# A change to a kernel

A Trainium2 kernel in raw Bass. Each change is traced through the code before it is run; then its result is given, and at the end why.

## The inputs

From the reference program:

~~~python
D_MODEL = 1024
BATCH = 1
SEQ = 512
DEPTH = 1
CTX_LEN = 256
GRID_W = 64
EPS = 1e-6
ATT_HEADS = 8
ATT_KV_HEADS = 2
ATT_GROUP = ATT_HEADS // ATT_KV_HEADS
HEAD_DIM = 128
ROPE_PAIRS_PER_AXIS = HEAD_DIM // 4
ROPE_THETA = 10000.0
Q_BLOCK = 128
GLA_HEADS = 4
GLA_DK = 64
GLA_DV = 128
GLA_RANK = 16
GLA_TAU = 16.0
GLA_CHUNK = 64
HY_WIDTH = 512
HY_ORDER = 2
HY_BANDS = 16
HY_EMB = 1 + 2 * HY_BANDS
HY_FFN = 64
HY_DECAY_SLOW = -math.log(1e-2) / 1.5
HY_DECAY_FAST = -math.log(1e-2) / 0.3
N_EXPERTS = 16
N_GROUPS = 4
EXPERTS_PER_GROUP = N_EXPERTS // N_GROUPS
TOP_K = 2
D_EXPERT = 512
N_BRANCH = 3
ATT_Q_W = ATT_HEADS * HEAD_DIM
ATT_KV_W = ATT_KV_HEADS * HEAD_DIM
GLA_K_W = GLA_HEADS * GLA_DK
GLA_V_W = GLA_HEADS * GLA_DV
KV_SPLITS = (ATT_KV_W, ATT_KV_W, GLA_K_W, GLA_V_W, 2 * GLA_RANK)
REST_SPLITS = (ATT_Q_W, GLA_K_W, GLA_V_W, 3 * HY_WIDTH, N_BRANCH * D_MODEL)
N_KV_COLS = sum(KV_SPLITS)
N_IN = N_KV_COLS + sum(REST_SPLITS)
N_MEM = 256
MEM_HEADS = 4
def setup_inputs(seed=0):
    out = dict(first_inputs(seed))
    for name, value in second_inputs(seed + 1).items():
        if name != "x":
            out[name + "_2"] = value
    return out
def setup_inputs(seed=0):
    import zlib
    import numpy as np
    out = dict(_drawn_inputs(seed))
    spreads = {}
    factors = {'ctx': 2.738,
     'q_norm_g': 6.952,
     'k_norm_g': 6.95,
     'gla_ba': 8.0,
     'gla_norm_g': 3.5,
     'hy_conv_b': 3.591,
     'hy_pos_b1': 7.25,
     'hy_sin_freq': 6.853,
     'hy_pos_b2': 8.0,
     'hy_decay': 3.036,
     'g_mix_2': 3.203,
     'b_gate_2': 25.126,
     'conv_b_2': 3.497,
     'b_rg_a_2': 57.53,
     'b_rg_x_2': 54.757,
     'rel_bias_2': 8.0,
     'g_mem_2': 8.0,
     'g_mlp_2': 4.635}
    for name, (base, spread) in spreads.items():
        noise = np.random.default_rng([zlib.crc32(name.encode()), seed]).standard_normal(out[name].shape)
        drawn = base * np.exp(spread * noise) if base else spread * noise
        out[name] = jnp.asarray(drawn.astype(out[name].dtype))
    for name, factor in factors.items():
        out[name] = (out[name] * factor).astype(out[name].dtype)
    return out
~~~

## The kernel

This version passes the check below. Parts that the changes do not touch are left out, as marked.

~~~python
from contextlib import ExitStack, contextmanager
import numpy as np
import concourse.bass as bass
from concourse import mybir
from concourse.alu_op_type import AluOpType as ALU
F32 = mybir.dt.float32
F32R = mybir.dt.float32r
ACT = mybir.ActivationFunctionType
AX = mybir.AxisListType
P = 128
D = 1024
KD = D // P
S = 512
NCTX = 256
ST = S // P
CT = NCTX // P
EPS = 1e-6
HALF = 512
RING = 6
# ... lines 20 to 38 left out
class Ring:
# ... lines 40 to 47 left out
    def add_matrix(self, name, w, c0, c1):
        rows = w.shape[0]
# ... lines 50 to 54 left out
    def first(self, name):
        return [n for n, _ in self.plan].index(name)
# ... lines 57 to 62 left out
    def issue_until(self, sp, n):
        for k in range(self.issued, min(n, len(self.plan))):
            if k >= RING:
                sp.wait_ge(self.used, k - RING + 1)
            sp.dma_start(self.view(k), self.plan[k][1]).then_inc(self.arrived[k % RING], 16)
        self.issued = max(self.issued, min(n, len(self.plan)))
class Core:
    def __init__(self, nc, ctx, T):
        self.nc, self.T = nc, T
        self.ring = Ring(nc, ctx)
# ... lines 73 to 75 left out
        self.ident = ctx.enter_context(nc.sbuf_tensor("ident", [P, P], F32))
        self.ones = ctx.enter_context(nc.sbuf_tensor("ones", [P, P], F32))
        self.mods = ctx.enter_context(nc.sbuf_tensor("mods", [P, 96], F32))
        self.ps = ctx.enter_context(nc.psum_tensor("ps", [P, 8, 512], F32))
        self.router = ctx.enter_context(nc.sbuf_tensor("router", [P, (KD + 1) * NEXP + 2 * P], F32))
        self.banks = [[ctx.enter_context(nc.semaphore(f"sig{b}_{i}")) for i in range(NSIG)] for b in range(2)]
        self.loaded = ctx.enter_context(nc.semaphore("loaded"))
        self.load_base = 0
        self.stage = 0
    def loads(self, k):
        return self.load_base + 16 * k
    def signals(self, n):
        self.stage += 1
        self.idle = self.banks[(self.stage + 1) % 2]
        return self.banks[self.stage % 2][:n]
# ... lines 91 to 95 left out
    def region(self, low, high, dtype=F32):
        self.regions += 1
        kind = self.rounded if dtype == F32R else self.plain
        with self.nc.sbuf_tensor(f"region{self.regions}", [P, (high - low) * 256], dtype) as mem:
# ... lines 100 to 109 left out
    def at(self, kb, *dims):
        return self.find(self.plain, kb, dims)
# ... lines 112 to 123 left out
def accumulate(pe, out, pairs):
    for n, (l, r) in enumerate(pairs):
        last = pe.matmul(out, l, r, start=(n == 0), stop=(n == len(pairs) - 1))
    return last
# ... lines 128 to 130 left out
        ins = pe.matmul(out, w[:, k % 4, col:col + m], x[:, k, tokens], start=(k == 0), stop=(k == KD - 1))
    return ins
def split_products(pe, out, triples, before=None):
# ... lines 134 to 140 left out
def arrived(K, pe, n, count=2):
    for k in range(n, n + count):
        pe.wait_ge(K.ring.arrived[k % RING], K.ring.arrival(k))
def release(K, pe, count=2):
# ... lines 145 to 155 left out
def mod_stage(K):
    r, T = K.ring, K.T
    act_ready, rows_copied, turned, modded, loaded, ident_in, inputs_in = K.signals(7)
    n0 = r.first("mod")
    GROUPS, BODY = 12, 3
    sc, rows = K.sc, K.at(64, BODY, HALF)[0:2]
    cols = K.ps[:, 0, 0:96]
    w = T["w_mod"].rearrange("(h t p) c -> h p t c", h=2, p=P)
    with K.nc.Block() as block:
        @block.sync
        def _(sp):
            sp.dma_start(K.vecs[:, :], T["vecs"]).then_inc(loaded, 16)
            r.issue_until(sp, 1)
            sp.dma_start(K.ident[:, :], T["k_ident"]).then_inc(ident_in, 16)
            r.issue_until(sp, RING)
            with sp.Fori(1, GROUPS // BODY) as i:
                for s in range(RING):
                    sp.wait_ge(r.used, i * RING + (n0 + s + 1 - RING))
# ... lines 174 to 179 left out
            for dst, src in router_loads(K):
                sp.dma_start(dst, src).then_inc(inputs_in, 16)
# ... lines 182 to 184 left out
        def _(act):
# ... lines 186 to 189 left out
            with act.Fori(0, GROUPS // BODY) as i:
                for g in range(BODY):
                    act.wait_ge(r.used, i * RING + (n0 + 2 * g + 2))
                    act.activation(rows[:, g, :], K.ps[0:2, 1 + g, :], ACT.Copy).then_inc(rows_copied, 1)
        @block.tensor
        def _(pe):
            pe.wait_ge(act_ready, 2)
            pe.wait_ge(ident_in, 16)
            with pe.Fori(0, GROUPS // BODY) as i:
                def turn(g):
# ... lines 200 to 203 left out
                    ins.then_inc(turned, 1)
# ... lines 205 to 218 left out
        def _(dve):
# ... lines 220 to 222 left out
            dve.wait_ge(turned, GROUPS)
# ... lines 224 to 235 left out
def mod_col(K, part, t, b=0):
    o = 2 * (part * KD + t) + b
    return K.mods[:, o:o + 1]
def norm_stage(K, items, tmp, store=None):
    sq_done, stored, mean_done, rec_done, rstd_done, scaled, shifted, sq_used = K.signals(8)
    sq = K.at(tmp, 4, S)
    rec, rstd = K.at(tmp + 8, S), K.at(tmp + 10, S)
    with K.nc.Block() as block:
        @block.sync
        def _(sp):
            K.start(sp)
            if store is not None:
                for t in range(KD):
                    sp.wait_ge(scaled, t + 1)
                    sp.dma_start(store[t * P:(t + 1) * P, :], items[0][2][:, t, :]).then_inc(stored, 16)
                sp.wait_ge(stored, 16 * KD)
        @block.scalar
        def _(act):
            for j, (x, n, out, gain, shift) in enumerate(items):
# ... lines 255 to 261 left out
                if shift is not None:
                    for t in range(KD):
                        act.wait_ge(scaled, j * KD + t + 1)
                        act.activation(out[:, t, :], out[:, t, :], ACT.Identity, bias=shift(t)).then_inc(shifted, 1)
# ... lines 266 to 291 left out
def qk_stage(K):
# ... lines 293 to 306 left out
    with K.nc.Block() as block:
# ... lines 308 to 317 left out
        def _(pe):
            def raw(j):
# ... lines 320 to 324 left out
                project(K, pe, n, col, P, x, slice(0, ntok), K.ps[:, j % 3, 0:ntok]).then_inc(raw_done, 1)
                if n != n0 and col == 3 * P:
                    release(K, pe)
            def values():
                for t in range(ST + CT):
                    x, o = (K.hT, t * P) if t < ST else (K.hcT, (t - ST) * P)
                    if t >= 2:
                        pe.wait_ge(v_copied, t - 1)
                    accumulate(pe, K.ps[:, 5 + t % 2, 0:256],
                               [(x[:, k, o:o + P], r.view(n0 + k // 4)[:, k % 4, 256:512]) for k in range(KD)])\
                        .then_inc(v_done, 1)
                release(K, pe)
# ... lines 337 to 343 left out
            def swapped(j):
                if items[j][5]:
# ... lines 346 to 348 left out
                    else:
                        pe.wait_ge(K.loaded, K.loads(3))
# ... lines 351 to 361 left out
        def _(act):
            def copy_v(t):
                act.wait_ge(v_done, t + 1)
                act.activation(K.v[:, t, :], K.ps[:, 5 + t % 2, 0:256], ACT.Copy).then_inc(v_copied, 1)
# ... lines 366 to 383 left out
        def _(dve):
# ... lines 385 to 401 left out
            def rotate(j):
                rotary, dest = items[j][5:7]
                if rotary:
                    q = rope_no[j]
                    dve.wait_ge(qn_done, j + 1)
                    dve.wait_ge(K.loaded, K.loads(3))
                    dve.tensor_tensor(t1[:, q % 2, :], qn[:, j % 2, :], cos, ALU.mult).then_inc(t1_done, 1)
                    dve.wait_ge(swap_done, q + 1)
                    dve.tensor_tensor(t2[:, q % 2, :], K.ps[:, 4, :], sin, ALU.mult).then_inc(t2_done, 1)
                    dve.wait_ge(t1_done, q + 1)
                    dve.wait_ge(t2_done, q + 1)
                    dve.tensor_tensor(dest, t1[:, q % 2, :], t2[:, q % 2, :], ALU.add).then_inc(out_done, 1)
            for j in range(NI + 1):
                if j < NI:
                    invert(j)
                    norm(j)
                if j >= 1:
                    rotate(j - 1)
            dve.wait_ge(out_done, rope_no[NI])
    K.load_base = K.loads(3)
def items_stage(K, items, issue=None, beside=None, banks=(0, 1, 2, 3)):
    r = K.ring
    mm_done, act_out, dve_out, *others = K.signals(9)
    count = {"act": 0, "dve": 0}
    emptied = []
    for it in items:
        count[it["eng"]] += 1
        emptied.append((act_out if it["eng"] == "act" else dve_out, count[it["eng"]]))
    NB = len(banks)
    beside = beside(K, others, emptied) if beside else {"loads": 0}
    def work(name, eng, j):
        step = beside.get(name, {}).get(j)
        if step:
            step(eng)
    with K.nc.Block() as block:
        if "pool" in beside:
            @block.gpsimd
            def _(pool):
                beside["pool"](pool)
# ... lines 441 to 450 stand in the diff
                for n in it.get("first", ()):
                    arrived(K, pe, n, 1)
                if j >= NB:
                    pe.wait_ge(*emptied[j - NB])
                it["mm"](pe, K.ps[:, banks[j % NB], :]).then_inc(mm_done, 1)
                if it.get("rel"):
                    release(K, pe, it["rel"])
                work("pe", pe, j)
        @block.scalar
        def _(act):
            for j, it in enumerate(items):
                if it["eng"] == "act":
                    act.wait_ge(mm_done, j + 1)
                    it["out"](act, K.ps[:, banks[j % NB], :]).then_inc(act_out, 1)
                work("act", act, j)
        @block.vector
        def _(dve):
            for j, it in enumerate(items):
                if it["eng"] == "dve":
                    dve.wait_ge(mm_done, j + 1)
                    it["out"](dve, K.ps[:, banks[j % NB], :]).then_inc(dve_out, 1)
                work("dve", dve, j)
    K.load_base = K.loads(beside["loads"])
def channel_item(K, n, col, m, x, ntok, dest, eng="act", func=ACT.Copy, first=(), rel=0, pairs=None, **kw):
    def mm(pe, bank):
        if pairs is not None:
            return accumulate(pe, bank[0:m, 0:ntok], pairs)
        return project(K, pe, n, col, m, x, slice(0, ntok), bank[0:m, 0:ntok])
    def out(e, bank):
        if eng == "act":
            return e.activation(dest, bank[0:m, 0:ntok], func, **kw)
        return e.tensor_copy(dest, bank[0:m, 0:ntok])
    return {"first": first, "mm": mm, "rel": rel, "eng": eng, "out": out}
def token_item(K, n, c0, c1, x, tok, dest, eng="act", func=ACT.Copy, first=(), rel=0, **kw):
    def mm(pe, bank):
        return accumulate(pe, bank[:, 0:c1 - c0],
                          [(x[:, k, tok], K.ring.view(n + k // 4)[:, k % 4, c0:c1]) for k in range(KD)])
    def out(e, bank):
        if eng == "act":
            return e.activation(dest, bank[:, 0:c1 - c0], func, **kw)
        return e.tensor_copy(dest, bank[:, 0:c1 - c0])
    return {"first": first, "mm": mm, "rel": rel, "eng": eng, "out": out}
def gla_project_stage(K):
    r = K.ring
    n = r.first("gk")
    items = []
    for t in range(2):
        items.append(channel_item(K, n, t * P, P, K.hT, S, K.gk[:, t, 0:S], first=(n, n + 1) if t == 0 else ()))
# ... lines 499 to 501 left out
    for d in range(2):
        items.append(channel_item(K, n, 16 * d, 16, K.hT, S, K.ga[d][0:16, 0:S], first=(n, n + 1) if d == 0 else ()))
# ... lines 504 to 506 left out
    for t in range(2):
        items.append(channel_item(K, n, t * P, P, K.hT, S, K.gq[:, t, :], func=ACT.Copy, scale=0.125,
                                  first=(n, n + 1) if t == 0 else (), rel=2 if t == 1 else 0))
    n += 2
    for t in range(6):
        x, o = (K.hT, t * P) if t < ST else (K.hcT, (t - ST) * P)
        items.append(token_item(K, n, 0, 512, x, slice(o, o + P), K.gv[:, t, :], eng=("act", "dve")[t % 2],
                                first=(n, n + 1) if t == 0 else (), rel=2 if t == 5 else 0))
    n += 2
    for t in range(ST):
        items.append(token_item(K, n, 0, 512, K.hT, slice(t * P, t * P + P), K.og[:, t, :], func=ACT.Silu,
                                first=(n, n + 1) if t == 0 else (), rel=2 if t == 3 else 0))
    items_stage(K, items, issue=n + 2, beside=gla_decay_work, banks=(0, 1, 2))
def gla_decay_work(K, signals, emptied):
    T = K.T
    L = S + NCTX
    *chains, z_done, kend_done, turned, copied = signals
# ... lines 524 to 532 left out
    def decays(pe, pair):
        if pair == 0:
            pe.wait_ge(K.loaded, K.loads(2))
            for j in (6, 7):
                pe.wait_ge(*emptied[j])
        else:
            pe.wait_ge(copied, 2)
        for u in (pair, pair + 1):
            w = wa2[:, u // 2, u % 2 * P:(u % 2 + 1) * P]
            bank = 3 + 2 * (u % 2)
            pe.matmul(K.ps[:, bank, :], w, K.ga[u // 2][0:16, 0:S], start=True, stop=True)
            pe.matmul(K.ps[:, bank + 1, 0:NCTX], w, K.ga[u // 2][0:16, S:L], start=True, stop=True).then_inc(z_done, 1)
    def turn(pe, pair):
        for u in (pair, pair + 1):
# ... lines 547 to 550 left out
            ins.then_inc(turned, 1)
# ... lines 552 to 554 left out
    A, B, C, E, F, X = zip(*scratch)
# ... lines 556 to 568 left out
    def copy(act, pair):
        for u in (pair, pair + 1):
            act.wait_ge(turned, u + 1)
            act.activation(K.kend[:, :, u, :], z_of(u).rearrange("p (t c) -> p t c", c=P), ACT.Copy)\
                .then_inc(copied, 1)
    def last(act):
# ... lines 575 to 577 left out
        act.activation(K.tot[:, :, :], K.tot[:, :, :], ACT.Exp, scale=1 / 16).then_inc(copied, 1)
        act.wait_ge(copied, 5)
# ... lines 580 to 582 left out
    def sums(dve, u):
        d, (A, B, C, E, F, X) = u // 2, scratch[u % 2]
        step(dve, u, 3, lambda: dve.tensor_scalar(B, z_of(u), K.vec("gla_ba", u), 0.0, ALU.add, ALU.min))
        step(dve, u, 4, lambda: dve.tensor_tensor(C, B, A, ALU.subtract))
        step(dve, u, 5, lambda: dve.tensor_tensor_scan(E, mask, C, 0.0, ALU.mult, ALU.add))
        dve.wait_ge(chains[u % 2], u // 2 * STEPS + 6)
        dve.tensor_copy(K.tot[:, u, 0:8], E[:, 0:S].rearrange("p (c t) -> p c t", t=64)[:, :, 63])\
            .then_inc(kend_done, 1)
        dve.tensor_copy(K.tot[:, u, 8:9], E[:, L - 1:L]).then_inc(kend_done, 1)
        n = kd[0] = kd[0] + 2
        dve.wait_ge(kend_done, n)
        tl, tc = K.tot[:, u, 0:8].unsqueeze(2).broadcast_to([P, 8, 64]), K.tot[:, u, 8:9].broadcast_to([P, NCTX])
        if d == 1:
            dve.tensor_tensor(E, C, E, ALU.subtract).then_inc(kend_done, 1)
            dve.wait_ge(kend_done, n + 1)
            dve.tensor_tensor(c64(E), c64(E), tl, ALU.add).then_inc(kend_done, 1)
            dve.tensor_tensor(E[:, S:L], E[:, S:L], tc, ALU.add).then_inc(kend_done, 1)
            dve.wait_ge(kend_done, n + 3)
            kd[0] = n + 3
        dve.tensor_tensor(c64(F), tl, c64(E), ALU.subtract).then_inc(kend_done, 1)
        kd[0] += 1
        dve.wait_ge(kend_done, kd[0])
        step(dve, u, 6, lambda: dve.tensor_tensor(F[:, S:L], tc, E[:, S:L], ALU.subtract))
    def scale(dve, u):
        p, (A, B, C, E, F, X) = u % 2, scratch[u % 2]
        step(dve, u, 10, lambda: dve.tensor_tensor(K.qdec[:, u, :], K.gq[:, p, :], A[:, 0:S], ALU.mult))
        step(dve, u, 11, lambda: dve.tensor_tensor(K.kinv[:, u, :], K.gk[:, p, 0:S], B[:, 0:S], ALU.mult))
        if u >= 2:
            dve.wait_ge(turned, u - 1)
        step(dve, u, 12, lambda: dve.tensor_tensor(X, K.gk[:, p, :], F, ALU.mult))
    def both(f, pair):
        def run(dve):
            if f is sums and pair == 0:
                dve.wait_ge(K.loaded, K.loads(2))
# ... lines 617 to 632 left out
def gla_chunk_stage(K):
    T = K.T
    (cs_done, st_done, att_done, masked, o_done, sq_done, mean_done, rec_done, rstd_done, y_done, turned,
     copied, init_done) = K.signals(13)
# ... lines 637 to 642 left out
    stats = K.at(49, 3, 16)
    states = K.states
    with K.nc.Block() as block:
# ... lines 646 to 655 left out
        def _(pe):
            for u in range(4):
# ... lines 658 to 661 left out
                for h in range(2):
                    rows = slice(64 * h, 64 * h + 64)
# ... lines 664 to 671 left out
            def scores(a):
                t, h = a // 4, a % 4
                rows, toks = slice(64 * (h % 2), 64 * (h % 2) + 64), slice(t * P, (t + 1) * P)
# ... lines 675 to 683 left out
            def outputs(a):
                t, h = a // 4, a % 4
                rows, toks = slice(64 * (h % 2), 64 * (h % 2) + 64), slice(t * P, (t + 1) * P)
# ... lines 687 to 700 left out
                ins.then_inc(o_done, 1)
# ... lines 702 to 706 left out
            for a in range(16):
                t, h = a // 4, a % 4
                if h == 0:
                    pe.wait_ge(y_done, a + 4)
                    if t >= 2:
                        pe.wait_ge(copied, t - 1)
                ins = pe.transpose(K.ps[:, 4 + t % 2, h * P:(h + 1) * P], K.og[:, t, h * P:(h + 1) * P], K.ident[:, :])
                if h == 3:
                    ins.then_inc(turned, 1)
        @block.scalar
        def _(act):
            for a in range(16):
                act.wait_ge(o_done, a + 1)
# ... lines 720 to 769 left out
    K.load_base = K.loads(2)
def attention_stage(K, heads, nk, scores, values, dest, scale, tmp):
    s_done, max_done, bias_done, exp_done, rec_done, normed, turned, copied, o_done, o_copied = K.signals(10)
    NB, NJ = heads * ST, nk // P
    Pb = K.at(tmp, 3, nk)
    PT = K.at(tmp + 3 * nk / 256, 2, NJ, S)
    st = K.at(tmp + 3 * nk / 256 + 2 * NJ * 2, 4, NB)
    with K.nc.Block() as block:
# ... lines 778 to 810 left out
        def _(act):
            for a in range(NB + 3):
                if a < NB:
# ... lines 814 to 816 left out
                    act.activation(Pb[:, a % 3, :], sbank(a), ACT.Exp, bias=st[:, 1, a:a + 1], scale=scale,
                                   accum_out=st[:, 2, a:a + 1]).then_inc(exp_done, 1)
# ... lines 819 to 941 left out
    K.load_base = K.loads(4)
class HiddenLayers:
    F = 64
    def __init__(self, K, signals):
        self.K, F = K, self.F
        self.mm_done, self.chain, self.sin_done = signals
# ... lines 948 to 952 left out
        for dst, src in ((self.pos, T["k_pos"]), (self.w1, T["hy_pos_w1"]), (self.w2, T["hy_pos_w2"]),
                         (self.cols, T["hy_cols"])):
            pool.dma_start(dst, src).then_inc(self.K.loaded, 16)
    def pe(self, pe, layer):
        K = self.K
# ... lines 958 to 964 left out
        K, a, b, c, cols, chain = self.K, self.a, self.b, self.c, self.cols, self.chain
# ... lines 966 to 1139 left out
    K.load_base = K.loads(4)
# ... lines 1141 to 1150 left out
def merge_stage(K, name, branches, parts, mT, tmp, bias=None, gate=None):
# ... lines 1152 to 1162 left out
    def part(i, lo):
# ... lines 1164 to 1171 left out
    with K.nc.Block() as block:
# ... lines 1173 to 1199 left out
        def _(pe):
            def count(sem):
                pe.matmul(K.ps[:, 7, 511:512], K.ones[:, :], K.ones[:, 0:1], start=True, stop=True).then_inc(sem, 1)
            for i in range(NI):
                y, kt = branches[i % 3]
# ... lines 1205 to 1261 left out
        def _(dve):
# ... lines 1263 to 1266 left out
            sums = 0
# ... lines 1268 to 1438 left out
    at = {key: c for c, key in enumerate(order)}
# ... lines 1440 to 1593 left out
def moe_overflow_stage(K):
# ... lines 1595 to 1601 left out
    def part(s):
# ... lines 1603 to 1608 left out
    with K.nc.Block() as block:
        @block.sync
        def _(sp):
            K.start(sp)
            def body(i):
                e = sp.value_load(K.over_list[0:1, bass.ds(i, 1)], min_val=0, max_val=NEXP - 1)
                sp.wait_ge(freed, i + 1)
                for s in range(6):
                    h = slice((s % 2) * HALF, (s % 2 + 1) * HALF)
                    src = (wg, wg, wu, wu)[s][bass.ds(e, 1), h, :] if s < 4 else wd[bass.ds(e, 1), :, h]
                    sp.dma_start(part(s), src.rearrange("o (t p) c -> p (o t) c", p=P)).then_inc(came, 16)
                sp.dma_start(row, K.gate_rows[bass.ds(e, 1), :].broadcast_to([P, S])).then_inc(came, 16)
# ... lines 1621 to 1670 left out
def lru_weights_stage(K):
    T = K.T
    zeroed, chain, exp_done, stored = K.signals(4)
# ... lines 1674 to 1676 left out
    with K.nc.Block() as block:
        @block.sync
        def _(sp):
            K.start(sp)
            sp.wait_ge(zeroed, 1)
            for m, name in enumerate(("w_rg_a_2", "w_rg_x_2")):
                for h in range(2):
                    blocks = T[name].rearrange("(t h) i j -> h i t j", h=2)[h]
                    sp.dma_start(K.rg[64 * h:64 * h + 64, m, :, 64 * h:64 * h + 64], blocks).then_inc(stored, 16)
            sp.wait_ge(stored, 64)
        @block.scalar
        def _(act):
            act.wait_ge(chain, 1)
            act.activation(e, e, ACT.Exp).then_inc(exp_done, 1)
        @block.vector
        def _(dve):
# ... lines 1693 to 1700 left out
            dve.wait_ge(exp_done, 1)
# ... lines 1702 to 1712 left out
def lru_stage(K):
# ... lines 1714 to 1719 left out
    with K.nc.Block() as block:
# ... lines 1721 to 1725 left out
        def _(pe):
            for t in range(LT + 1):
                if t < LT:
# ... lines 1729 to 1733 left out
                    project(K, pe, n, (t % 4) * P, P, K.hT, slice(0, S), K.ps[:, t % 2, :]).then_inc(x_done, 1)
                    if t >= 2:
                        pe.wait_ge(gelu_done, t - 1)
                    project(K, pe, n + 2, (t % 4) * P, P, K.hT, slice(0, S), K.ps[:, 4 + t % 2, :]).then_inc(g_done, 1)
# ... lines 1738 to 1748 left out
            for c in range(4):
# ... lines 1750 to 1753 left out
                project(K, pe, nq, c * P, P, K.hT, slice(0, S), K.ps[:, qm_banks[c], :]).then_inc(qm_done, 1)
            release(K, pe)
        @block.scalar
        def _(act):
            for t in range(LT + 1):
# ... lines 1759 to 1764 left out
                if t >= 1:
# ... lines 1766 to 1775 left out
                    act.activation(aa[:, b, :], rr[:, b, :], ACT.Exp, scale=K.lru_rate[:, u:u + 1])\
                        .then_inc(exp_done, 1)
# ... lines 1778 to 1781 left out
            for c in range(4):
                act.wait_ge(qm_done, c + 1)
                act.activation(K.qm[:, c, :], K.ps[:, qm_banks[c], :], ACT.Copy).then_inc(qm_out, 1)
            act.wait_ge(qm_out, 4)
        @block.vector
        def _(dve):
            for t in range(LT + 1):
# ... lines 1789 to 1795 left out
                if t >= 1:
# ... lines 1797 to 1809 left out
                    dve.wait_ge(exp_done, u + 1)
# ... lines 1811 to 1816 left out
                    dve.tensor_tensor(K.ylruT[:, u, :], th[:, b, :], ge[:, b, :], ALU.mult).then_inc(y_done, 1)
            dve.wait_ge(y_done, LT)
def memory_project_stage(K):
    n = K.ring.first("mem")
    items = [channel_item(K, n, t * P, P, K.memT, NCTX, K.kmT[:, t, :], eng=("act", "dve")[t % 2],
                          first=(n, n + 1) if t == 0 else (), rel=2 if t == 3 else 0) for t in range(4)]
    n += 2
    items += [token_item(K, n, 0, 512, K.memT, slice(t * P, t * P + P), K.vm[:, t, :], eng=("act", "dve")[t],
                         first=(n, n + 1) if t == 0 else (), rel=2 if t == 1 else 0) for t in range(2)]
    items_stage(K, items, issue=n + 2)
def group_tokens(v, g, j):
    return v[:, j * P:(j + 1) * P] if g == 0 else v.rearrange("p (l r) -> p r l", r=4)[:, j, :]
def dilated_project_stage(K):
    n0 = K.ring.first("qkv")
    items = []
    for c in range(12):
        n = n0 + 2 * (c // 4)
        dest = K.qd[:, c, :] if c < 6 else K.kd[:, c - 6, :]
        items.append(channel_item(K, n, (c % 4) * P, P, K.hT, S, dest, eng="act" if c < 6 else "dve",
                                  first=(n, n + 1) if c % 4 == 0 else (), rel=2 if c % 4 == 3 else 0,
                                  **({"scale": 0.125} if c < 6 else {})))
    for g in range(3):
        n = n0 + 6 + 2 * (g // 2)
        for j in range(4):
            c0 = 256 * (g % 2)
            def mm(pe, bank, g=g, j=j, n=n, c0=c0):
                return accumulate(pe, bank[:, 0:256],
                                  [(group_tokens(K.hT[:, k, :], g, j), K.ring.view(n + k // 4)[:, k % 4, c0:c0 + 256])
                                   for k in range(KD)])
            dest = K.vd[:, g * 4 + j, :]
            items.append({"first": (n, n + 1) if (g != 1 and j == 0) else (), "mm": mm,
                          "rel": 2 if (g > 0 and j == 3) else 0, "eng": "act" if j % 2 else "dve",
                          "out": (lambda e, bank, dest=dest: e.activation(dest, bank[:, 0:256], ACT.Copy)) if j % 2 else
                                 (lambda e, bank, dest=dest: e.tensor_copy(dest, bank[:, 0:256]))})
    items_stage(K, items, issue=n0 + 10, beside=bias_work)
NU = 384
# ... lines 1853 to 1860 stand in the diff
            pool.dma_start(dst, src).then_inc(K.loaded, 16)
        pool.wait_ge(K.loaded, K.loads(5))
    def sp(sp):
# ... lines 1864 to 1875 stand in the diff
            pe.matmul(K.ps[0:4, 4 + g, 0:NU], table[:, 4 * g:4 * g + 4], hot[:, g, :], start=True, stop=True)\
                .then_inc(mm_done, 1)
    def dve(dve):
        dve.wait_ge(K.loaded, K.loads(5))
# ... lines 1880 to 1905 stand in the diff
            K.start(sp)
# ... lines 1907 to 1952 stand in the diff
            pe.wait_ge(chain, 11)
            for i in range(6):
                if i >= 2:
                    pe.wait_ge(part, i - 1)
                pe.matmul(K.ps[:, i % 2, :], K.pick[:, (i % 2) * P:(i % 2 + 1) * P], drow[:, i // 2, :], start=True,
# ... lines 1958 to 1985 stand in the diff
                act.wait_ge(chain, 2 + g + 1)
                act.activation(mrow[:, g, :], mrow[:, g, :], ACT.Exp).then_inc(e_done, 1)
# ... lines 1988 to 2013 stand in the diff
            dve.tensor_tensor(m, m, mrow[:, 2, :], ALU.max).then_inc(chain, 1)
            dve.wait_ge(chain, 2)
            for g in range(3):
                dve.tensor_tensor(mrow[:, g, :], mrow[:, g, :], m, ALU.subtract).then_inc(chain, 1)
            t0 = tmp[0:4, 0, :]
            for g in range(3):
                dve.wait_ge(e_done, g + 1)
                dve.wait_ge(chain, 5 if g == 0 else 5 + g)
                if g == 0:
                    dve.tensor_tensor(m, drow[:, 0, :], mrow[:, 0, :], ALU.mult).then_inc(chain, 1)
                else:
                    dve.tensor_tensor(drow[:, g, :], drow[:, g, :], mrow[:, g, :], ALU.mult).then_inc(chain, 1)
            dve.wait_ge(chain, 8)
            dve.tensor_tensor(t0, drow[:, 1, :], drow[:, 2, :], ALU.add).then_inc(summed, 1)
            dve.wait_ge(summed, 1)
            dve.tensor_tensor(m, m, t0, ALU.add).then_inc(summed, 1)
            dve.wait_ge(summed, 2)
            dve.reciprocal(m, m).then_inc(summed, 1)
            dve.wait_ge(summed, 3)
            for g in range(3):
                dve.tensor_tensor(drow[:, g, :], mrow[:, g, :], m, ALU.mult).then_inc(chain, 1)
            dve.wait_ge(o_copied, 12)
            for i in range(6):
                g, pr = i // 2, i % 2
                dve.wait_ge(bc_done, i + 1)
                dest = K.odT[:, pr, :]
                dve.tensor_tensor(dest if g == 0 else tmp[:, pr, :], K.ps[:, i % 2, :], num[:, i, :], ALU.mult)\
                    .then_inc(part, 1)
                dve.wait_ge(part, i + 1)
                if g:
                    dve.tensor_tensor(dest, dest, tmp[:, pr, :], ALU.add).then_inc(summed, 1)
                    dve.wait_ge(summed, 3 + i - 1)
def memory_attention_stage(K):
    attention_stage(K, 4, NCTX, lambda h, i: [(slice(0, NCTX), K.qm[:, h, i * P:(i + 1) * P], K.kmT[:, h, :])],
                    lambda h, j: K.vm[:, j, h * P:(h + 1) * P], lambda h: K.omT[:, h, :], P ** -0.5, 116)
def mlp_stage(K):
    r, T = K.ring, K.T
    (h_hi_done, h_lo_done, w_hi_done, spent, up_done, relu_done, prod_done, hid_hi_done, hid_done, down_done,
     x_added) = K.signals(11)
    n0 = r.first("mlp")
    UNITS, CH, FT = 8, 4, 4
    BODY = 3
# ... lines 2056 to 2061 left out
    def raw(c):
        return r.slots[(n0 + c) % RING]
    def part(c, lo):
# ... lines 2065 to 2067 left out
    with K.nc.Block() as block:
        @block.sync
        def _(sp):
            K.start(sp)
            with sp.Fori(0, LOOPS) as i:
                for k in range(BC):
                    c = k + RING
                    u, s = i * BODY + c // CH, c % CH
                    sp.wait_ge(r.used, i * BC + (n0 + c - RING + 1))
                    src = (win[s * HALF:(s + 1) * HALF, bass.ds(u * HALF, HALF)] if s < 2 else
                           wout[bass.ds(u * HALF, HALF), (s - 2) * HALF:(s - 1) * HALF])
                    sp.dma_start(raw(c).rearrange("p (t c) -> p t c", c=HALF), src.rearrange("(t p) c -> p t c", p=P))\
                        .then_inc(r.arrived[(n0 + c) % RING], 16)
            r.issued = n0 + RING + LOOPS * BC
            r.issue_until(sp, n0 + UNITS * CH + RING)
        @block.gpsimd
        def _(pool):
            def rest(c, i):
                pool.wait_ge(w_hi_done, i * BC + c + 1)
                pool.tensor_tensor(flat(part(c, 1)), raw(c)[:, :], flat(part(c, 0)).bitcast(F32), ALU.subtract)\
# ... lines 2088 to 2133 left out
        def _(act):
            def high(c, i):
                n = n0 + c
                act.wait_ge(r.arrived[n % RING], i * 32 + r.arrival(n))
                if c >= CH:
                    act.wait_ge(spent, i * BC + c - CH + 1)
                act.activation(flat(part(c, 0)), raw(c)[:, :], ACT.Copy).then_inc(w_hi_done, 1)
# ... lines 2141 to 2147 left out
            for k in range(KD):
                if k == 4:
                    high(1, 0)
                act.activation(h_hi[:, k, :], K.hT[:, k, :], ACT.Copy).then_inc(h_hi_done, 1)
# ... lines 2152 to 2197 left out
def host_constants():
# ... lines 2199 to 2219 left out
    first = np.ones(P, f32)
    first[0] = 0.0
# ... lines 2222 to 2239 left out
    for g, (dil, each) in enumerate(((1, 1), (4, 1), (4, 4))):
        for j in range(NU):
            off = 255 - j
# ... lines 2243 to 2283 left out
def build(nc, T, out, upto=99, debug=None):
    with ExitStack() as ctx:
        K = Core(nc, ctx, T)
        K.out = out
        K.sc = ctx.enter_context(nc.sbuf_tensor("silu_c", [P, KD, 2], F32))
        g = ctx.enter_context(nc.sbuf_tensor("gains", [P, 24], F32))
        K.gain1, K.gain1c, K.gain2 = g[:, 0:8], g[:, 8:16], g[:, 16:24]
        K.tot = ctx.enter_context(nc.sbuf_tensor("chunk_decay", [P, 4, 9], F32))
        K.over_list = ctx.enter_context(nc.sbuf_tensor("overflow_list", [1, NEXP + 1], mybir.dt.int32))
        K.gate_rows = nc.dram_tensor("gate_rows", (NEXP, S), F32).ap()
        plan_block1(K)
        K.bias_rows = nc.dram_tensor("bias_rows", (3, 4, NU), F32).ap()
# ... lines 2296 to 2373 left out
    K.ylruT, K.odT, K.omT = K.at(32, 6, S), K.at(44, 2, S), K.at(48, 4, S)
    K.rg = K.at(120, 2, 6, P)
    K.qd, K.kd, K.vd, K.qm = K.at(56, 6, S), K.at(68, 6, S), K.at(80, 12, 256), K.at(92, 4, S)
    K.kmT, K.vm = K.at(100, 4, NCTX), K.at(104, 2, 512)
    K.hank0, K.hank1, K.hank2 = K.at(108, 4, 256), K.at(112, 4, P), K.at(114, 4, P)
    K.memT = K.at(56, KD, NCTX)
    K.lru_rate, K.flip, K.pick = K.at(151.5, 6), K.at(151, P), K.at(150, 256)[0:4]
# ... lines 2381 to 2391 left out
def merge2_stages(K):
    return [
        lambda: merge_stage(K, "merge2", [(K.ylruT, 6), (K.odT, 2), (K.omT, 4)], 56, K.at(120, KD, S), 136,
                            bias="b_gate_2"),
# ... lines 2396 to 2402 left out
    K.hcT = K.at(32, KD, NCTX)
    K.yattT, K.yglaT = K.at(40, 8, S), K.at(56, 4, S)
    K.gq, K.gv, K.gk, K.og = K.at(64, 2, S), K.at(72, 6, 512), K.at(84, 2, 768), K.at(90, 4, 512)
    K.ga = [K.at(60, 768), K.at(68, 768)]
    K.qdec, K.kinv, K.kend, K.states = K.at(100, 4, S), K.at(108, 4, S), K.at(116, 6, 4, P), K.at(128, 4, 9, P)
    K.kT, K.v, K.qT = K.at(72, 2, S + NCTX), K.at(78, 6, 256), K.at(84, 8, S)
    K.yhyT, K.x2T, K.x1, K.z = (K.at(64 + 8 * i, 4, S) for i in range(4))
    K.Rf, K.If, K.edge, K.hid = K.at(128, 4, S), K.at(136, 4, S), K.at(144, S), K.at(146, S)[0:64]
# ... lines 2411 to 2430 left out
    K.h_hi, K.h_lo = K.rounded_at(32, ST, D), K.rounded_at(48, ST, D)
    K.gates, K.place, K.slot_no = K.at(150, 64), K.at(150.25, 64 + GE), router_views(K)[3]
# ... lines 2433 to 2446 left out
~~~

## The check

Each version is built for the chip and then run in the instruction-level simulator with its race detector on. The run must end, and the outputs must be finite and agree with the reference within bounds. A version can fail by a data race, a semaphore race, a deadlock, NaN or inf, wrong values, a read of memory that it has not written, or a refusal by the build. The simulator fills memory that was never written with NaN and refuses most reads of bytes that still belong to an earlier tile. The race detector takes semaphore waits and drains, with what follows from them, as order. Queue order serves between TensorE's matmuls and transposes, except in the row-tile case below; on another engine it does not order a compute instruction's write after an earlier compute instruction's read, whatever the distance. It also counts as data races, when nothing orders them, two engines on one PSUM bank and 32-partition quadrant, reads included; two matmuls from different row tiles of one tiling mode into one bank and quadrant; and two Pool instructions in which different Q7 cores both read or both write the same 16 partitions, the cores being counted from each operand's start partition. A wait on an engine's compute instruction covers its earlier compute instructions. Most reads of SBUF or PSUM bytes last written under another tensor's name are refused, padding included.

## Change 1, to the kernel above

~~~diff
--- before.py
+++ after.py
@@ -441,10 +441,11 @@
         @block.sync
         def _(sp):
             K.start(sp)
+            if "sp" in beside:
+                r.issue_until(sp, beside["issue"])
+                beside["sp"](sp)
             if issue is not None:
                 r.issue_until(sp, issue + RING)
-            if "sp" in beside:
-                beside["sp"](sp)
         @block.tensor
         def _(pe):
             for j, it in enumerate(items):
@@ -1853,8 +1854,9 @@
 def bias_work(K, signals, emptied):
     T = K.T
     table, hot, neg, u = K.at(116, 12)[0:32], K.at(117, 3, NU)[0:32], K.at(122, 3, NU)[0:4], K.at(127, 3, NU)[0:4]
-    mm_done, added, stored, read = signals[:4]
+    mm_done, added, stored, read, flipped = signals[:5]
     rows = K.bias_rows
+    hanks = [K.hank0[:, 0:2, :], K.hank0[:, 2:4, :], K.hank1, K.hank2]
     def pool(pool):
         for dst, src in ((table, T["rel_bias_2"]), (hot, T["k_bucket"]), (neg, T["k_neg"]),
                          (K.flip, T["k_flip"]), (K.pick, T["k_pick"])):
@@ -1864,12 +1866,10 @@
         sp.wait_ge(added, 3)
         sp.dma_start(rows.rearrange("g h n -> h g n"), u).then_inc(stored, 16)
         sp.wait_ge(stored, 16)
-        n = 0
         for h in range(4):
             for dst, off, c in ((K.hank0, 0, 256), (K.hank1, 4 * NU + P, P), (K.hank2, 8 * NU + P, P)):
-                sp.dma_start(dst[:, h, :], bass.AP(rows.tensor, off + h * NU, [[1, P], [1, c]])).then_inc(read, 16)
-                n += 16
-        sp.wait_ge(read, n)
+                sp.dma_start(dst[:, 2 * (h % 2) + h // 2, :], bass.AP(rows.tensor, off + h * NU, [[1, P], [1, c]]))\
+                    .then_inc(read, 16)
     def pe(pe):
         pe.wait_ge(K.loaded, K.loads(5))
         for g in range(3):
@@ -1880,26 +1880,50 @@
         for g in range(3):
             dve.wait_ge(mm_done, g + 1)
             dve.tensor_tensor(u[:, g, :], K.ps[0:4, 4 + g, 0:NU], neg[:, g, :], ALU.add).then_inc(added, 1)
-    return {"loads": 5, "pool": pool, "sp": sp, "pe": {4: pe}, "dve": {4: dve}}
+    def flip(pe):
+        pe.wait_ge(added, 3)
+        pe.wait_ge(read, 16 * 12)
+        for i, t in enumerate(hanks):
+            if i == 3:
+                pe.wait_ge(flipped, 1)
+            pe.matmul(K.ps[:, 4 + i % 3, :], K.flip, t.rearrange("p h n -> p (h n)"), start=True, stop=True)\
+                .then_inc(mm_done, 1)
+    def keep(dve):
+        for i, t in enumerate(hanks):
+            dve.wait_ge(mm_done, 3 + i + 1)
+            dve.tensor_copy(t.rearrange("p h n -> p (h n)"), K.ps[:, 4 + i % 3, :]).then_inc(flipped, 1)
+        dve.wait_ge(flipped, 4)
+    return {"loads": 5, "pool": pool, "sp": sp, "issue": K.ring.first("qkv") + 2 + RING, "pe": {4: pe, 17: flip}, "dve": {4: dve, 17: keep}}
 def dilated_attention_stage(K):
-    (s_done, max_done, neg_done, exp_done, turned, copied, o_done, o_copied, st_turned, st_copied, chain, e_done,
-     bc_done, part, summed) = K.signals(15)
-    units = [(g, j, h) for g in range(3) for j in range(4) for h in range(4)]
-    NUNIT = len(units)
-    Pb, PT = K.at(116, 3, 256), K.at(119, 2, 2, P)
-    stats = K.at(121, 3, NUNIT)
+    (s_done, biased, neg_done, exp_done, turned, copied, o_done, o_copied, st_copied, chain, e_done,
+     bc_done, part, summed) = K.signals(14)
+    batches = [(g, j) for g in range(3) for j in range(4)]
+    NB, HEADS = len(batches), 4
+    blocks = [2 if g == 0 and j else 1 for g, j in batches]
+    first_block = [sum(blocks[:b]) for b in range(NB + 1)]
+    Pb, PT = K.at(44, 3, 1024), K.at(116, 3, 512)
+    stats = K.at(148, 3, NB * HEADS)
     num = K.at(122, 6, S)
     mrow, drow = K.at(134, 3, S)[0:4], K.at(140, 3, S)[0:4]
     m, tmp = K.at(146, S)[0:4], K.at(116, 2, S)
     def keys(g, j):
         return ([j - 1, j] if j else [0]) if g == 0 else [j]
-    def hank(g, j, h):
-        return (K.hank0[:, h, 0:256] if j else K.hank0[:, h, P:256]) if g == 0 else (K.hank1, K.hank2)[g - 1][:, h, :]
+    def bias(b):
+        g, j = batches[b]
+        t = (K.hank0, K.hank1, K.hank2)[g]
+        return (t if j else t[:, :, P:256]) if g == 0 else t
     def key_view(g, j, rows, c):
         v = K.kd[rows, c, :]
         return v[:, (j - 1) * P:(j + 1) * P] if g == 0 and j else group_tokens(v, g, j)
     def spread(v, g, j):
         return group_tokens(v, g, j)
+    def at(h):
+        return 2 * (h % 2) + h // 2
+    def probs(b):
+        n = P * blocks[b]
+        return Pb[:, b % 3, 0:HEADS * n].rearrange("p (a k) -> p a k", k=n)
+    def sums(b, i):
+        return stats[:, i, b * HEADS:(b + 1) * HEADS].rearrange("p (r a) -> p a r", a=2)
     with K.nc.Block() as block:
         @block.sync
         def _(sp):
@@ -1907,46 +1931,49 @@
         @block.tensor
         def _(pe):
             def scores(b):
-                g, j, h = units[b]
-                c, rows = g * 2 + h // 2, slice(64 * (h % 2), 64 * (h % 2) + 64)
-                nk = P * len(keys(g, j))
+                g, j = batches[b]
+                n = P * blocks[b]
                 if b >= 2:
-                    pe.wait_ge(exp_done, b - 1)
-                out = K.ps[:, b % 2, 0:nk]
-                pe.matmul(out, K.flip, hank(g, j, h), start=True, stop=False)
-                pe.matmul(out, group_tokens(K.qd[rows, c, :], g, j), key_view(g, j, rows, c), start=False, stop=True)\
-                    .then_inc(s_done, 1)
+                    pe.wait_ge(biased, b - 1)
+                for h in range(HEADS):
+                    c, rows = g * 2 + h // 2, slice(64 * (h % 2), 64 * (h % 2) + 64)
+                    out = K.ps[:, 2 * (b % 2) + h % 2, (h // 2) * n:(h // 2 + 1) * n]
+                    ins = pe.matmul(out, group_tokens(K.qd[rows, c, :], g, j), key_view(g, j, rows, c), start=True,
+                                    stop=True)
+                ins.then_inc(s_done, 1)
             def turn(b):
-                g, j, h = units[b]
-                pe.wait_ge(exp_done, b + 1)
+                pe.wait_ge(exp_done, (b + 1) * HEADS)
+                for i in range(blocks[b]):
+                    u = first_block[b] + i
+                    if u >= 2:
+                        pe.wait_ge(copied, u - 1)
+                    for h in range(HEADS):
+                        ins = pe.transpose(K.ps[:, 4 + u % 2, h * P:(h + 1) * P],
+                                           probs(b)[:, at(h), i * P:(i + 1) * P], K.ident[:, :])
+                    ins.then_inc(turned, 1)
+            def values(b):
+                g, j = batches[b]
+                bank = 6 + b % 2
                 if b >= 2:
-                    pe.wait_ge(copied, b - 1)
-                ks = keys(g, j)
-                for i in range(len(ks)):
-                    ins = pe.transpose(K.ps[:, 2 + b % 2, i * P:(i + 1) * P], Pb[:, b % 3, i * P:(i + 1) * P],
-                                       K.ident[:, :])
-                ins.then_inc(turned, 1)
-            def values(b):
-                g, j, h = units[b]
-                ks = keys(g, j)
-                if h == 3:
-                    q = b // 4
-                    if q >= 1:
-                        pe.wait_ge(st_copied, 2 * q)
-                    for i in (0, 2):
-                        ins = pe.transpose(K.ps[0:4, 6, (i // 2) * P:(i // 2 + 1) * P], stats[:, i, b - 3:b + 1],
-                                           K.ident[:, :])
-                    ins.then_inc(st_turned, 1)
-                if h == 0 and b >= 8:
-                    pe.wait_ge(o_copied, b // 4 - 1)
-                pe.wait_ge(copied, b + 1)
-                out = K.ps[64 * (h % 2):64 * (h % 2) + 64, 4 + (b // 4) % 2, (h // 2) * P:(h // 2 + 1) * P]
-                accumulate(pe, out, [(K.vd[:, g * 4 + kt, 64 * h:64 * h + 64], PT[:, b % 2, i, :])
-                                     for i, kt in enumerate(ks)]).then_inc(o_done, 1)
-            for a in range(NUNIT + 3):
-                if a < NUNIT:
+                    pe.wait_ge(o_copied, b - 1)
+                    pe.wait_ge(st_copied, 2 * (b - 1))
+                for i in (0, 2):
+                    pe.transpose(K.ps[0:4, bank, 256 + (i // 2) * P:256 + (i // 2 + 1) * P],
+                                 stats[:, i, b * HEADS:(b + 1) * HEADS], K.ident[:, :])
+                pe.wait_ge(copied, first_block[b + 1])
+                for pr in range(2):
+                    for i, kt in enumerate(keys(g, j)):
+                        u = first_block[b] + i
+                        for h in (2 * pr, 2 * pr + 1):
+                            out = K.ps[64 * (h % 2):64 * (h % 2) + 64, bank, pr * P:(pr + 1) * P]
+                            ins = pe.matmul(out, K.vd[:, g * 4 + kt, 64 * h:64 * h + 64],
+                                            PT[:, u % 3, h * P:(h + 1) * P], start=(i == 0),
+                                            stop=(i == blocks[b] - 1))
+                ins.then_inc(o_done, 1)
+            for a in range(NB + 3):
+                if a < NB:
                     scores(a)
-                if 0 <= a - 2 < NUNIT:
+                if 0 <= a - 2 < NB:
                     turn(a - 2)
                 if a >= 3:
                     values(a - 3)
@@ -1958,28 +1985,26 @@
                           stop=True).then_inc(bc_done, 1)
         @block.scalar
         def _(act):
+            def weigh(b):
+                act.wait_ge(neg_done, 2 * (b + 1))
+                for h in range(HEADS):
+                    c = b * HEADS + h
+                    act.activation(probs(b)[:, at(h), :], probs(b)[:, at(h), :], ACT.Exp, bias=stats[:, 1, c:c + 1],
+                                   accum_out=stats[:, 2, c:c + 1]).then_inc(exp_done, 1)
             def empty(b):
-                g, j, h = units[b]
-                if h == 3:
-                    q = b // 4
-                    act.wait_ge(st_turned, q + 1)
-                    for dst, c in ((mrow, 0), (drow, 1)):
-                        act.activation(spread(dst[:, g, :], g, j), K.ps[0:4, 6, c * P:(c + 1) * P],
-                                       ACT.Copy).then_inc(st_copied, 1)
-                    act.wait_ge(o_done, b + 1)
-                    for pr in range(2):
-                        ins = act.activation(spread(num[:, 2 * g + pr, :], g, j),
-                                             K.ps[:, 4 + q % 2, pr * P:(pr + 1) * P], ACT.Copy)
-                    ins.then_inc(o_copied, 1)
-            for b in range(NUNIT + 3):
-                if b < NUNIT:
-                    g, j, h = units[b]
-                    nk = P * len(keys(g, j))
-                    act.wait_ge(neg_done, b + 1)
-                    if b >= 3:
-                        act.wait_ge(turned, b - 2)
-                    act.activation(Pb[:, b % 3, 0:nk], K.ps[:, b % 2, 0:nk], ACT.Exp, bias=stats[:, 1, b:b + 1],
-                                   accum_out=stats[:, 2, b:b + 1]).then_inc(exp_done, 1)
+                g, j = batches[b]
+                bank = 6 + b % 2
+                act.wait_ge(o_done, b + 1)
+                for dst, c in ((mrow, 0), (drow, 1)):
+                    act.activation(spread(dst[:, g, :], g, j), K.ps[0:4, bank, 256 + c * P:256 + (c + 1) * P],
+                                   ACT.Copy).then_inc(st_copied, 1)
+                for pr in range(2):
+                    ins = act.activation(spread(num[:, 2 * g + pr, :], g, j), K.ps[:, bank, pr * P:(pr + 1) * P],
+                                         ACT.Copy)
+                ins.then_inc(o_copied, 1)
+            for b in range(NB + 3):
+                if b < NB:
+                    weigh(b)
                 if b >= 3:
                     empty(b - 3)
             for g in range(3):
@@ -1988,26 +2013,33 @@
         @block.vector
         def _(dve):
             def maximum(b):
-                g, j, h = units[b]
+                n = P * blocks[b]
                 dve.wait_ge(s_done, b + 1)
-                dve.tensor_reduce(stats[:, 0, b:b + 1], K.ps[:, b % 2, 0:P * len(keys(g, j))], AX.X, ALU.max)\
-                    .then_inc(max_done, 1)
-                dve.wait_ge(max_done, b + 1)
-                dve.tensor_scalar(stats[:, 1, b:b + 1], stats[:, 0, b:b + 1], -1.0, None, ALU.mult)\
+                if b >= 3:
+                    dve.wait_ge(turned, first_block[b - 2])
+                s = K.ps[:, 2 * (b % 2):2 * (b % 2) + 2, 0:2 * n]
+                for r in range(2):
+                    ins = dve.tensor_tensor(probs(b)[:, 2 * r:2 * r + 2, :],
+                                            s[:, r, :].rearrange("p (a k) -> p a k", k=n),
+                                            bias(b)[:, 2 * r:2 * r + 2, :], ALU.add)
+                ins.then_inc(biased, 1)
+                dve.wait_ge(biased, b + 1)
+                dve.tensor_reduce(sums(b, 0), probs(b).rearrange("p (a r) k -> p a r k", a=2), AX.X, ALU.max)\
                     .then_inc(neg_done, 1)
-            for a in range(NUNIT + 2):
-                if a < NUNIT:
+                dve.wait_ge(neg_done, 2 * b + 1)
+                dve.tensor_scalar(stats[:, 1, b * HEADS:(b + 1) * HEADS], stats[:, 0, b * HEADS:(b + 1) * HEADS], -1.0,
+                                  None, ALU.mult).then_inc(neg_done, 1)
+            for a in range(NB + 2):
+                if a < NB:
                     maximum(a)
                 if a < 2:
                     continue
                 b = a - 2
-                g, j, h = units[b]
-                n = len(keys(g, j))
-                dve.wait_ge(turned, b + 1)
-                if b >= 2:
-                    dve.wait_ge(o_done, b - 1)
-                dve.tensor_copy(PT[:, b % 2, 0:n, :], K.ps[:, 2 + b % 2, 0:n * P].rearrange("p (i q) -> p i q", q=P))\
-                    .then_inc(copied, 1)
+                for u in range(first_block[b], first_block[b + 1]):
+                    dve.wait_ge(turned, u + 1)
+                    if u >= 3:
+                        dve.wait_ge(o_done, [first_block[q + 1] > u - 3 for q in range(NB)].index(True) + 1)
+                    dve.tensor_copy(PT[:, u % 3, :], K.ps[:, 4 + u % 2, :]).then_inc(copied, 1)
             dve.wait_ge(st_copied, 24)
             dve.tensor_tensor(m, mrow[:, 0, :], mrow[:, 1, :], ALU.max).then_inc(chain, 1)
             dve.wait_ge(chain, 1)
~~~

### Trace

1. The hunks in order.
 - `items_stage`, sync queue: `beside["sp"]` now runs before the last ring issue, after `r.issue_until(sp, beside["issue"])`.
 - `bias_work`: a fifth semaphore `flipped`; hank rows land in slot `2 * (h % 2) + h // 2`; the sync queue's wait on `read` goes; `flip` (PE) and `keep` (DVE) are added at item 17, on PSUM banks 4 to 6; an `"issue"` key is added.
 - `dilated_attention_stage`: 12 batches of 4 heads replace 48 units. `Pb` moves to 44 KB, `PT` is 116 to 122, `stats` is at 148. Scores use banks 0 to 3, turns 4 and 5, outputs and statistics 6 and 7. `max_done` and `st_turned` go, and `biased` comes in.

2. Does the moved sync work deadlock? Let n0 = `first("qkv")`. The first issue reaches n0+8, and its last slot waits for `used` >= n0+2. Item 3 has `rel` 2, so that count arrives after item 3. `beside["sp"]` then waits `added` 3. The PE's `pe` follows item 4, whose slots n0+2 and n0+3 are issued by then. It needs the Pool loads only, and DVE's step at 4 gives `added` 3. Items 8 and 12 need n0+4 to n0+7, all issued. Item 17 is in g=1 and uses n0+6 and n0+7. n0+8 is first needed at item 20, after `flip`. `flip` waits `read` 192 from 12 DMAs, and the sync queue can reach those. The second issue, to n0+16, waits for `used` up to n0+10, supplied by items 19 and 23. No cycle appears.

3. `items_stage` also serves `gla_decay_work`, whose return is left out. Would an `"sp"` there without `"issue"` fail? In the old order its sync work followed a ring issue that needs the last release, while `decays` waits `K.loaded`. The printed lines show no `"sp"` key there, so no fault rests on it.

4. `flip` and `keep`. `K.signals(9)` leaves 6 in `others`, so `signals[:5]` is legal. PE's `added` 3 wait says DVE has read banks 4 to 6. The matmuls go to banks 4, 5, 6, 4, and the fourth waits `flipped` 1, which is the copy of bank 4. `mm_done` runs 4 to 7, matching `3 + i + 1`. `keep` overwrites t only after the matmul that read it. DVE reaches 17 because all earlier items were already issued by PE, so PE's wait on `flipped` is met. The other items stay on banks 0 to 3. Each t flattens to 512 fp32 columns: 2x256 for the halves of hank0 and 4x128 for the others. One bank holds them. The removed sync wait on `read` is replaced by PE's, before any use. DVE ends on `flipped` 4, which covers its next-stage reads.

5. Does head order agree? Scores put head h in bank `2 * (b % 2) + h % 2`, columns `(h // 2) * n`. DVE takes bank r into probs slots 2r, 2r+1, so the slot is `2*(h%2)+h//2`, equal to `at(h)` and to the hank slot. `sums(b, 0)` views column h as (r a) with r = h//2, a = h%2, and emits [a, r]; the input has slot = 2a+r. Slot 1 (head 2) has a=0, r=1, column 2. This matches `c = b * HEADS + h` in `weigh`.

6. Row tiles in scores: heads 0 and 2 read partitions 0 to 63 and write the even bank, heads 1 and 3 the odd one. So the two row tiles never share a bank. The second `start=True` in a bank clears bits only; a Trainium skill page, "PSUM — Partial Sum Buffer", says the data stays, and each product is a single matmul. n = 256 gives 512 columns, a full bank.

7. Reuse of the score banks: batch b waits `biased` >= b-1, so batch b-2 has been added out of them. b=2 waits 1 and b=11 waits 10. The increment is on the second add, which covers the first.

8. `Pb` slot b % 3. b=3 waits `turned` >= `first_block[1]` = 1, i.e. batch 0 turned; b=11 waits `first_block[9]`, batches 0 to 8. `turned` follows `exp_done` of four heads, so ScalarE is covered too. DVE waits `biased` before its reduce, `neg_done` 2b+1 before negating, and ScalarE waits 2(b+1). A same-engine write after a read is covered by these waits.

9. `first_block` = 0,1,3,5,7,8,...,15. Turn u uses bank 4 + u % 2 and waits `copied` >= u-1. PT slot u % 3 for u=6 looks for a batch holding block 3: batch 2, so `o_done` 3. Could that hang? PE iteration 5 does scores(5), turn(3) and values(2). turn(3)'s block 6 wants `copied` 5, given by DVE iteration 4; values(2) also wants 5. DVE iteration 5 then copies 5 and 6. For u=4, `o_done` 2 comes from values(1) in PE iteration 4, after turn(2), whose block 4 wants `copied` 3, from DVE iteration 3. At the tail, u=14 wants block 11's batch 8, earlier than its own batch 11. The pipeline advances.

10. Banks 6 and 7. values(b) waits `o_copied` b-1 and `st_copied` 2(b-1): batch b-2 is out of the bank. ScalarE empties only after `o_done` b+1. Interleaved accumulations of heads 2pr and 2pr+1 lie in partitions 0-63 and 64-127, different quadrants, so one's start does not clear the other's bits. pr=1 starts after pr=0 has ended. The statistics transposes use columns 256 to 511 and finish their single writes first. Their inputs were covered by the `exp_done` wait in `turn(b)`.

11. Final part. `tmp` and `t0` overlap PT at 116. `st_copied` 24 now follows `o_done` 12, as `empty` waits `o_done` first, so PE has read all of PT. `odT` at 44 overlaps Pb slot 0, and `o_copied` 12 precedes its write. The banks 0 and 1 used by the broadcasts follow `chain` 11, after all DVE reads of scores.

12. Space: Pb is 3x4096 = 12288 bytes, 44 to 56, over odT and omT; ylruT ends at 44. stats is 576 bytes from 148, past m's end and below pick at 150. The stage order is in left-out lines, so whether omT is already live cannot be settled; the printed lines show `memory_attention_stage` as its writer. Whether 44 to 56 is one region is also unseen. New reads of Pb follow full DVE writes of the same views.

13. Operands: each add has one PSUM input and one SBUF input; the reduce takes three free dims to two; PSUM reads are fp32. Pool touches none of this.

14. No fault found. The riskiest access is PT reuse with two-block batches, closed by the `o_done` wait with `first_block[q + 1] > u - 3`. Next is Pb over omT, which depends on unseen stage order. The forecast is a pass.

Verdict before the run: it passes the check (chance of passing: 80 in 100).

### Result

The version passed the check. It also gave the right result on a Trainium2 chip.

## Why change 1 passed

A near version deadlocked:

~~~text
DeadlockException: Deadlock detected!
simulate(): machine quiescent with 48 timeline(s) still parked — deadlock:
  core 0 I-8107: parked on SemWait { wait: SyncWait { sync_type: semaphore, id: 106, ant_name: Some("used"), wait_mode: sem_ge_imm, wait_value: Some(201), wait_reg: None }, receive_overhead_ns: 0 }
  core 0 I-8295: parked on SemWait { wait: SyncWait { sync_type: semaphore, id: 114, ant_name: Some("sig0_7"), wait_mode: sem_ge_imm, wait_value: Some(1), wait_reg: None }, receive_overhead_ns: 29 }
[cut]
~~~

From that version to this one:

~~~diff
--- before.py
+++ after.py
@@ -1894,5 +1894,5 @@
             dve.tensor_copy(t.rearrange("p h n -> p (h n)"), K.ps[:, 4 + i % 3, :]).then_inc(flipped, 1)
         dve.wait_ge(flipped, 4)
-    return {"loads": 5, "pool": pool, "sp": sp, "issue": K.ring.first("qkv") + 2 + RING, "pe": {4: pe, 17: flip}, "dve": {4: dve, 18: keep}}
+    return {"loads": 5, "pool": pool, "sp": sp, "issue": K.ring.first("qkv") + 2 + RING, "pe": {4: pe, 17: flip}, "dve": {4: dve, 17: keep}}
 def dilated_attention_stage(K):
     (s_done, biased, neg_done, exp_done, turned, copied, o_done, o_copied, st_copied, chain, e_done,
~~~

The tightest place is the handshake between `flip` and `keep`. `flip` sends four matmuls to three banks, so its fourth runs `pe.wait_ge(flipped, 1)` and PE cannot go on to item 18 until DVE has copied bank 4. The line that keeps this right is `"dve": {4: dve, 17: keep}`: both queues take the step after item 17, whose product PE has already issued. Item 17 is g=1, j=1, so its output belongs to ScalarE, and DVE passes straight from item 16 to `keep`.

The near version differs only in `18: keep`. Item 18 (j=2) is a DVE item, so DVE first waits for the stage's `mm_done` 19. PE would issue that product only after `flip`, which needs `flipped` 1, and that comes only from `keep`. Each waits for the other.

The message fits. With `K.signals(9)`, three names come first and `flipped` is the fifth of `others`, hence index 7: `sig0_7`, value 1. The timeline on `used` 201 is likely the sync queue in the last `issue_until`, waiting for item 19's release. The DVE entry is not in the printed part of the message. The deciding rule, that a wait must not need work queued behind it, comes from the code and the message.

The trace in hindsight. Step 4 decided it: "DVE reaches 17 because all earlier items were already issued by PE" is the fact that breaks at 18. It did not add that item 17's output goes to ScalarE. Step 2's ring counts recount correctly: `used` n0+2 after item 3 and n0+10 after item 23, where n0 is `first("qkv")`. Steps 5 to 9 also recount, with `o_done` 3 for block 6 and 9 for block 14. Step 3 rested on the left-out return of `gla_decay_work`, and step 12 on unseen stage order; the pass settles both doubts for the simulator, and the chip gave the right result.

To carry over. When a handshake between two engines is hung on item indices in their queues, check that the consumer's index does not sit behind an item whose product the producer issues only after the handshake.
